# A change to a kernel

A Trainium2 kernel in raw Bass. Each change is traced through the code before it is run; then its result is given, and at the end why.

## The inputs

From the reference program:

~~~python
D_MODEL = 1024
BATCH = 1
SEQ = 1024
DEPTH = 2
CHUNK = 64
CONV_WIDTH = 512
CONV_GROUPS = 8
CONV_K = 3
RWKV_WIDTH = 512
RWKV_HEAD = 64
RWKV_HEADS = RWKV_WIDTH // RWKV_HEAD
D_DECAY_LORA = 64
D_AAA_LORA = 64
D_GATE_LORA = 128
A_COLS = 3 * CONV_WIDTH
RWKV_COLS = 3 * RWKV_WIDTH + D_DECAY_LORA + D_AAA_LORA + D_GATE_LORA
EVEN_IN_COLS = A_COLS + RWKV_COLS
EVEN_MIX_WIDTH = CONV_WIDTH + RWKV_WIDTH
N_HEADS = 16
N_KV_HEADS = 2
GROUP = N_HEADS // N_KV_HEADS
HEAD_DIM = 64
WINDOW = 128
WINDOW_CHUNKS = WINDOW // CHUNK
BAND = WINDOW_CHUNKS * CHUNK
QKV_COLS = (N_HEADS + 2 * N_KV_HEADS) * HEAD_DIM
D_FF = 4 * D_MODEL
EPS = 1e-6
LNX_EPS = 64e-5
NEG_INF = -1e30
N_EVEN = (DEPTH + 1) // 2
N_ODD = DEPTH // 2
kernel_name = "hybrid_conv_rwkv7_swa_sink_encoder"
_drawn_inputs = setup_inputs
def setup_inputs(seed: int = 0) -> dict:
    key = jax.random.key(seed)
    ks = jax.random.split(key, 32)
    nrm = lambda k, shape, scale: jax.random.normal(k, shape, jnp.float32) * scale
    d = D_MODEL
    return {
        "x": nrm(ks[0], (BATCH, SEQ, d), 1.0),
        "norm_mix": 1.0 + nrm(ks[1], (DEPTH, d), 0.02),
        "norm_mlp": 1.0 + nrm(ks[2], (DEPTH, d), 0.02),
        "mlp_up": nrm(ks[3], (DEPTH, d, D_FF), d ** -0.5),
        "mlp_down": nrm(ks[4], (DEPTH, D_FF, d), D_FF ** -0.5),
        "w_in_ab": nrm(ks[5], (N_EVEN, d, EVEN_IN_COLS), d ** -0.5),
        "conv_w": nrm(ks[6], (N_EVEN, CONV_K, CONV_WIDTH), CONV_K ** -0.5),
        "shift_mu": jax.random.uniform(ks[7], (N_EVEN, RWKV_COLS), jnp.float32),
        "w0": jax.random.uniform(ks[8], (N_EVEN, RWKV_WIDTH), jnp.float32, -3.0, 1.0),
        "w_decay2": nrm(ks[9], (N_EVEN, D_DECAY_LORA, RWKV_WIDTH), 0.5 * D_DECAY_LORA ** -0.5),
        "a0": nrm(ks[10], (N_EVEN, RWKV_WIDTH), 0.1),
        "w_aaa2": nrm(ks[11], (N_EVEN, D_AAA_LORA, RWKV_WIDTH), 0.5 * D_AAA_LORA ** -0.5),
        "w_gate2": nrm(ks[12], (N_EVEN, D_GATE_LORA, RWKV_WIDTH), D_GATE_LORA ** -0.5),
        "k_k": 0.85 + nrm(ks[13], (N_EVEN, RWKV_WIDTH), 0.05),
        "k_a": 1.0 + nrm(ks[14], (N_EVEN, RWKV_WIDTH), 0.05),
        "r_k": nrm(ks[15], (N_EVEN, RWKV_HEADS, RWKV_HEAD), 0.1),
        "lnx_w": 1.0 + nrm(ks[16], (N_EVEN, RWKV_WIDTH), 0.02),
        "lnx_b": nrm(ks[17], (N_EVEN, RWKV_WIDTH), 0.02),
        "w_out_ab": nrm(ks[18], (N_EVEN, EVEN_MIX_WIDTH, d), EVEN_MIX_WIDTH ** -0.5),
        "w_qkv": nrm(ks[19], (N_ODD, d, QKV_COLS), d ** -0.5),
        "q_gain": 1.0 + nrm(ks[20], (N_ODD, HEAD_DIM), 0.02),
        "k_gain": 1.0 + nrm(ks[21], (N_ODD, HEAD_DIM), 0.02),
        "sinks": nrm(ks[22], (N_ODD, N_HEADS), 0.5),
        "w_o": nrm(ks[23], (N_ODD, N_HEADS * HEAD_DIM, d), (N_HEADS * HEAD_DIM) ** -0.5),
    }
def setup_inputs(seed=0):
    import zlib
    import numpy as np
    out = dict(_drawn_inputs(seed))
    spreads = {}
    factors = {'w_decay2': 3.162,
     'a0': 3.376,
     'k_k': 8.0,
     'k_a': 3.184,
     'lnx_w': 8.0,
     'lnx_b': 8.0,
     'q_gain': 8.0,
     'k_gain': 8.0,
     'sinks': 4.662}
    for name, (base, spread) in spreads.items():
        noise = np.random.default_rng([zlib.crc32(name.encode()), seed]).standard_normal(out[name].shape)
        drawn = base * np.exp(spread * noise) if base else spread * noise
        out[name] = __import__('jax').numpy.asarray(drawn.astype(out[name].dtype))
    for name, factor in factors.items():
        out[name] = (out[name] * factor).astype(out[name].dtype)
    return out
~~~

## The kernel

This version passes the check below. Parts that the changes do not touch are left out, as marked.

~~~python
from contextlib import ExitStack
import numpy as np
import concourse.bass as bass
from concourse import mybir
from concourse.alu_op_type import AluOpType as ALU
ACT = mybir.ActivationFunctionType
AXX = mybir.AxisListType.X
F32 = mybir.dt.float32
F32R = mybir.dt.float32r
P = 128
D = 1024
S = 1024
KD = D // P
HALF = 512
NT = S // P
RH = 64
# ... lines 17 to 23 left out
WIN = 192
# ... lines 25 to 29 left out
V_MIX, V_MLP, V_MU, V_W0, V_A0, V_KK, V_KA, V_RK, V_LW, V_LB, V_CW, V_QG, V_KG = (
    0, 16, 32, 46, 50, 54, 58, 62, 66, 70, 74, 86, 87)
V_ROWS = 88
# ... lines 33 to 36 left out
N_EARLY = 15
N_LATE = 5
H_FILL = {"in": 0, "out": 1, "mlp0": 2, "qkv": 3, "wo": 4, "mlp1": 5}
def shape_constants():
# ... lines 41 to 61 left out
    first = seen & (key >= RH)
    c[:, C_DIST + WIN:C_END] = np.where(first, dist, np.float32(1e34))
    return c
def hybrid_trunk(nc, x, norm_mix, norm_mlp, mlp_up, mlp_down, w_in_ab, conv_w, shift_mu, w0,
# ... lines 66 to 69 left out
    def at(name, shape, kb, dt=F32):
        return nc.alloc_sbuf_tensor_at(name, [P] + shape, dt, offset=base + int(kb * 1024))
    X = at("residual", [KD, S], 0)
    Hh = at("h_hi", [KD, S], 32, F32R)
    Hl = at("h_lo", [KD, S], 64, F32R)
    WR = at("w_raw", [2, 1024], 96)
    WH = at("w_hi", [2, 1024], 104, F32R)
    WL = at("w_lo", [2, 1024], 112, F32R)
# ... lines 78 to 80 left out
    B2R, M3R, M4R = at("b2_raw", [2, 2, HALF], 144), at("t3_raw", [2, HALF], 190.5), at("t4_raw", [2, HALF], 198.5)
    B2H = at("b2_hi", [2, 2, HALF], 136, F32R)
    B2L = at("b2_lo", [2, 2, HALF], 144, F32R)
    B11H, B11L = at("b11_hi", [2, HALF], 152, F32R), at("b11_lo", [2, HALF], 156, F32R)
    M1H, M1L = at("t1_hi", [2, HALF], 160, F32R), at("t1_lo", [2, HALF], 164, F32R)
    M2H, M2L = at("t2_hi", [2, HALF], 168, F32R), at("t2_lo", [2, HALF], 172, F32R)
    M3H, M3L = at("t3_hi", [2, HALF], 176, F32R), at("t3_lo", [2, HALF], 190.5, F32R)
    M4H, M4L = at("t4_hi", [2, HALF], 194.5, F32R), at("t4_lo", [2, HALF], 198.5, F32R)
# ... lines 89 to 91 left out
    ST0 = at("stage0", [S + 4], 176)
    ST1 = at("stage1", [S + 4], 180.25)
    ST2 = at("stage2", [S + 4], 184.5)
    CON = at("constants", [C_END], 189)
    LOR = at("lora_w", [3, 4 * P], 197)
    VT = at("vectors", [96], 203)
    SNK = at("sink_cols", [NQ], 203.375)
    NSNK = at("minus_sinks", [NQ], 203.4375)
    T6 = at("prep_t6", [4, P], 203.5)
    GS = at("decay_ends", [2, 2, 4], 205.5)
    GSR = at("decay_ends_raw", [2, 4], 205.625)
    T7 = at("prep_t7", [4, P], 205.75)
    NR = at("key_norms", [2 * NP_], 188.84375)
    VR = at("group_norms", [2 * NP_], 188.875)
# ... lines 106 to 113 stand in the diff
    YLC = at("diag_y", [8, 32], 46)
    MTC = at("diag_mt", [8, 32], 47)
    TOK = at("token_major", [3, 4 * P], 48)
    MTRB = at("mt_rb", [8, 2, P], 56)
    ARBK = at("a_r_b_k_dec", [2, 4, 4, P], 64)
# ... lines 119 to 129 left out
    Q = at("q_then_o", [KD, S], 120)
# ... lines 131 to 134 left out
    QST = at("q_tile", [2, KD, P], 32)
# ... lines 136 to 140 left out
    STA = at("softmax_stats", [2, 6, NQ], 90)
    with ExitStack() as ctx:
        PS = ctx.enter_context(nc.psum_tensor("ps", [P, 8, HALF], F32))
        def sem(name):
            return ctx.enter_context(nc.semaphore(name))
        w_load = [sem("w_load0"), sem("w_load1")]
        w_hi, w_lo = sem("w_hi_done"), sem("w_lo_done")
        acc_done = sem("acc_done")
        acc_free = [sem("acc_free0"), sem("acc_free1")]
        h_hi, h_lo = sem("h_hi_done"), sem("h_lo_done")
        ident_in, const_in, late_in = sem("ident_in"), sem("const_in"), sem("late_const_in")
        x_in = [sem(f"x_in{j}") for j in range(4)]
        lora_zero, dist_in = sem("lora_pads_zero"), sem("distances_in")
        vec_t, vec_ok, eps_set = sem("vectors_transposed"), sem("vectors_ready"), sem("eps_set")
        pads_zero, conv_zero, shift_zero = sem("attn_pads_zero"), sem("conv_zero"), sem("shift_zero")
        x_tr, x_ev, x_gain = sem("x_transposed"), sem("x_evacuated"), sem("x_gained")
        block = ctx.enter_context(nc.Block())
        seq = {"act": sem("act_waited"), "pool": sem("pool_waited"), "dve": sem("dve_waited"), "pe": sem("pe_waited")}
        def waited(engine, name):
            engine.sem_inc(seq[name], 1)
        ident = CON[:, C_ID:C_ID + P]
        blk = CON[:, C_BLK:C_BLK + P]
        ones = CON[:, C_ONE:C_ONE + P]
        def vb(row, n=4, m=P):
            return VT[:, row:row + n].unsqueeze(2).to_broadcast([P, n, m])
        def over(ap, n):
            return ap.unsqueeze(1).to_broadcast([P, n, ap.shape[1]])
        def acc(a_slot, half=None):
            return (PS[:, 2 * a_slot:2 * a_slot + 2, :] if half is None
                    else PS[:, 2 * a_slot + half, :])
        def acc2(a_slot):
            return acc(a_slot).rearrange("p b n -> p (b n)")
# ... lines 173 to 178 left out
        def load_unit(sp, slot, u, src, k=8):
            sp.wait_ge(w_lo, u + 1)
            sp.dma_start(WR[:, slot].rearrange("p (k n) -> p k n", k=k), src).then_inc(w_load[slot], 16)
        def split_hi(act, slot, n, need):
            act.wait_ge(w_load[slot], 16 * n + 16)
            act.wait_ge(acc_done, need)
            nc.scalar.copy(WH[:, slot], WR[:, slot]).then_inc(w_hi, 1)
        def split_lo(dve, slot, u):
            dve.wait_ge(w_hi, u + 1)
            nc.vector.tensor_tensor(WL[:, slot], WR[:, slot], WH[:, slot].bitcast(F32),
                                    ALU.subtract).then_inc(w_lo, 1)
# ... lines 190 to 194 left out
        w_sum, s_hi, s_lo = sem("weight_sums"), sem("weight_sums_hi"), sem("weight_sums_lo")
# ... lines 196 to 205 left out
        def product(t, slot, a_slot, a_half, u, nk, step, off, xh, xl, ready=None, new_unit=True, between=None):
            if new_unit:
                t.wait_ge(w_lo, u + 3)
            t.wait_ge(acc_free[a_slot], a_half + 1)
            for k in range(nk):
                if between and k in between:
                    between[k]()
                if ready is not None:
                    t.wait_ge(ready[0], ready[1] + k + 1)
                w_h = WH[:, slot, k * step + off:k * step + off + P]
                w_l = WL[:, slot, k * step + off:k * step + off + P]
                for ww, xx in ((w_h, xh), (w_h, xl), (w_l, xh)):
                    first, last = k == 0 and ww is w_h and xx is xh, k == nk - 1 and ww is w_l
                    for half in range(2):
                        m = nc.tensor.matmul(acc(a_slot, half), ww,
                                             xx[:, k, half * HALF:(half + 1) * HALF],
                                             start=first, stop=last)
            m.then_inc(acc_done, 1)
        def dense_pe(t, name, units):
            u0, a0_ = STAGE[name]
            fill = H_FILL[name]
            with t.Fori(0, units // 2) as i:
                for j in range(2):
                    product(t, j, j, a0_ // 2 + i, u0 + 2 * i + j, 8, P, 0, Hh, Hl,
                            ready=(h_lo, 8 * fill) if j == 0 else None)
        class Track:
            def __init__(self, name, steps, start=0):
                self.sem, self.steps, self.next, self.start = sem(name), steps, 0, start
            def done(self, instruction, step):
                assert self.steps[self.next] == step, (self.steps[self.next], step)
                self.next = (self.next + 1) % len(self.steps)
                instruction.then_inc(self.sem, 1)
            def wait(self, engine, chunk, step):
                engine.wait_ge(self.sem, len(self.steps) * chunk + (self.start + self.steps.index(step) + 1))
# ... lines 240 to 251 left out
        half_done, half_staged = sem("last_up_half_done"), sem("last_up_half_staged")
        out_tr, out_st, out_dma = sem("out_transposed"), sem("out_staged"), [sem("out_dma0"), sem("out_dma1")]
        def out_part(t, j, ks):
            u0, a0_ = STAGE["out"]
            if ks[0] == 0:
                t.wait_ge(w_lo, u0 + j + 3)
                t.wait_ge(acc_free[j], a0_ // 2 + 1)
            for k in ks:
                t.wait_ge(h_lo, 8 * H_FILL["out"] + k + 1)
                w_h, w_l = WH[:, j, k * P:k * P + P], WL[:, j, k * P:k * P + P]
                for ww, xx in ((w_h, Hh), (w_h, Hl), (w_l, Hh)):
                    first, last = k == 0 and ww is w_h and xx is Hh, k == 7 and ww is w_l
                    for half in range(2):
                        m = nc.tensor.matmul(acc(j, half), ww, xx[:, k, half * HALF:(half + 1) * HALF],
                                             start=first, stop=last, skip_group_check=True)
            if ks[-1] == 7:
                m.then_inc(acc_done, 1)
        def out_pe_rest(t):
# ... lines 270 to 272 left out
            with t.Fori(1, 4) as i:
                for j in range(2):
                    product(t, j, j, a0_ // 2 + i, u0 + 2 * i + j, 8, P, 0, Hh, Hl)
        def out_transposes(t, k):
            chunk_done(t, "end", k)
            t.wait_ge(out_st, k + 1)
            for tile in range(NT):
                m = nc.tensor.transpose(bank(2 * (k % 2) + tile // 4)[:, tile % 4],
                                        X[:, k, tile * P:tile * P + P], ident)
            m.then_inc(out_tr, 1)
        acc_banks67 = PS[:, 6:8, :].rearrange("p b n -> p (b n)")
        def by_block(ap):
            return ap.rearrange("p (k m c) -> p k m c", k=4, m=2)
        def mlp_pe(t, l):
            u0, a0_ = STAGE[f"mlp{l}"]
            def up(g, j, between=None):
                product(t, j % 2, j % 2, a0_ // 2 + 2 * g + j // 2, u0 + 8 * g + j, 8, P, 0, Hh, Hl,
                        ready=(h_lo, 8 * H_FILL[f"mlp{l}"]) if j == 0 else None, between=between)
            def up_by_halves(g, j):
                slot = j - 2
                t.wait_ge(w_lo, u0 + 8 * g + j + 3)
                t.wait_ge(acc_free[slot], a0_ // 2 + 2 * g + 1 + 1)
                for half in (1, 0):
                    for k in range(8):
                        w_h, w_l = WH[:, slot, k * P:k * P + P], WL[:, slot, k * P:k * P + P]
                        for ww, xx in ((w_h, Hh), (w_h, Hl), (w_l, Hh)):
                            first, last = k == 0 and ww is w_h and xx is Hh, k == 7 and ww is w_l
                            m = nc.tensor.matmul(acc(slot, half), ww, xx[:, k, half * HALF:(half + 1) * HALF],
                                                 start=first, stop=last)
                    m.then_inc(half_done if half else acc_done, 1)
            def block_product(bank_n, wh, wl, bh, bl, new):
                for c in range(2):
                    for ww, xx in ((wh, bh), (wh, bl), (wl, bh)):
                        m = nc.tensor.matmul(PS[:, bank_n, :], ww[:, c], xx[:, c],
                                             start=new and c == 0 and ww is wh and xx is bh,
                                             stop=c == 1 and ww is wl, skip_group_check=True)
                return m
            def down(g, p, after):
                G, slot, x_bank, y_bank, z_bank = 8 * l + g, p % 2, 4 + p % 2, 6, 7
                ah, al = by_block(WH[:, slot]), by_block(WL[:, slot])
                sh, sl = WSH[:, slot], WSL[:, slot]
                def p4(q):
                    dn_dve.wait(t, G, f"p7_{q}")
                    op_lo.wait(t, G, "t4_1")
                    qh, ql = by_block(WH[:, q % 2]), by_block(WL[:, q % 2])
# ... lines 318 to 331 left out
                t.wait_ge(w_lo, u0 + 8 * g + 4 + p + 3)
# ... lines 333 to 360 left out
            def group(g, between, after=None):
                for j in range(2):
                    up(g, j, between if j == 0 else None)
# ... lines 364 to 367 left out
            group(0, norm_between(t, f"mlp{l}"))
            with t.Fori(1, NG - l) as g:
                group(g, None)
            if l == 1:
                group(NG - 1, None, out_transposes)
                out_transposes(t, KD - 2)
                out_transposes(t, KD - 1)
        sq_pool, sq_last, ss_add = sem("squares_pool"), sem("last_square"), sem("squares_added")
        ss_tok, rms_done, rinv_done = sem("sum_squares_tokens"), sem("rms_done"), sem("rms_inverted")
        rinv_tr, ri_done = sem("rms_inverse_transposed"), sem("rms_inverse_ready")
        x_sq = sem("x_squared")
        NORMS = {"in": 0, "mlp0": 1, "qkv": 2, "mlp1": 3}
        def chunk_done(engine, name, k):
            if name in ("qkv", "end"):
                last = f"p4_{k // 2}" if k % 2 else "p3_3" if k == 6 else f"p2_{k // 2}"
                dn_dve.wait(engine, NG - 1 if name == "qkv" else 2 * NG - 1, last)
            else:
                engine.wait_ge(acc_free[k % 2], (STAGE[name][1] - 8 + k) // 2 + 2)
        def residual_done(engine, name):
            chunk_done(engine, name, KD - 1)
        def norm_pool(pool, name):
            base = 13 * (NORMS[name] - 1)
            TT = nc.gpsimd.tensor_tensor
            for k in range(KD - 1):
# ... lines 392 to 394 left out
                TT((ST1 if k else ST2)[:, 0:S], X[:, k], X[:, k], ALU.mult).then_inc(sq_pool, 1)
# ... lines 396 to 398 left out
        def norm_act(act, name, row):
            n, f = NORMS[name], H_FILL[name]
            act.wait_ge(acc_done, STAGE[name][1] + 2)
            for k in range(KD):
                chunk_done(act, name, k)
                nc.scalar.activation(Hh[:, k], X[:, k], ACT.Copy, scale=VT[:, row + k:row + k + 1]).then_inc(h_hi, 1)
                if k == 0:
                    chunk_done(act, name, KD - 1)
                    nc.scalar.activation(ST0[:, 0:S], X[:, KD - 1], ACT.Square).then_inc(sq_last, 1)
                if k == 3:
                    act.wait_ge(ss_tok, n)
                    rms_root(act, PS[:, 4, 0:NT])
            rms_spread(act, n)
        def rms_root(act, sums):
            nc.scalar.activation(RIV[:, 0:NT], sums, ACT.Sqrt, bias=VT[:, 90:91], scale=1.0 / D).then_inc(rms_done, 1)
        def rms_spread(act, n):
            act.wait_ge(rinv_tr, n + 1)
            nc.scalar.copy(RI[:, :], PS[:, 4:6, :].rearrange("p b n -> p (b n)")).then_inc(ri_done, 1)
# ... lines 417 to 419 left out
        def norm_dve(dve, name, row):
            n, f = NORMS[name], H_FILL[name]
            for k in range(KD):
                dve.wait_ge(h_hi, 8 * f + k + 1)
                nc.vector.scalar_tensor_tensor(Hl[:, k], X[:, k], VT[:, row + k:row + k + 1],
                                               Hh[:, k].bitcast(F32), ALU.mult, ALU.subtract).then_inc(h_lo, 1)
                if k == 0:
                    dve.wait_ge(sq_last, n)
                    dve.wait_ge(sq_pool, 13 * n)
                    nc.vector.tensor_tensor(ST2[:, 0:S], ST2[:, 0:S], ST0[:, 0:S], ALU.add).then_inc(ss_add, 1)
# ... lines 430 to 432 left out
        def norm_between(t, name):
            n = NORMS[name]
            def sums():
                t.wait_ge(ss_add, n)
                for tile in range(NT):
                    m = nc.tensor.matmul(PS[:, 4, tile:tile + 1], ST2[:, tile * P:tile * P + P], ones[:, 0:1],
                                         start=True, stop=True)
                m.then_inc(ss_tok, 1)
            def spread():
                t.wait_ge(rinv_done, n + 1)
                for tile in range(NT):
                    m = nc.tensor.transpose(bank(4 + tile // 4)[:, tile % 4],
                                            RIV[:, tile:tile + 1].to_broadcast([P, P]), ident)
                m.then_inc(rinv_tr, 1)
            return {5: spread} if name == "in" else {2: sums, 5: spread}
        def bank(n):
            return PS[:, n, :].rearrange("p (a m) -> p a m", m=P)
        def scale_out(dve, dst, slot):
            nc.vector.tensor_tensor(dst, acc2(slot), RI[:, :], ALU.mult).then_inc(acc_free[slot], 1)
        def h_lo_split(dve, f, k, src, pos=None):
            pos = k if pos is None else pos
            dve.wait_ge(h_hi, 8 * f + pos + 1)
            nc.vector.tensor_tensor(Hl[:, k], src, Hh[:, k].bitcast(F32), ALU.subtract).then_inc(h_lo, 1)
        R = (ST1[:, 0:S], ST2[:, 0:S])
        T0H, T1H = slice(0, HALF), slice(HALF, S)
        def mlp_act(act, l, g, last=False):
# ... lines 459 to 462 left out
            def square(tile, step):
                squares.done(nc.scalar.activation(tile, tile, ACT.Square), step)
# ... lines 465 to 467 left out
            act.wait_ge(dn_pe.sem, 28 * G + 1)
            split_hi(act, 1, n, ag + 2)
            for j in range(2):
                split_hi(act, j, n + 1, ag + 3 + j)
# ... lines 472 to 477 left out
            for c in range(2):
# ... lines 479 to 491 left out
                if c == 0:
                    split_hi(act, 0, n + 2, ag + 5)
                    sums_hi(1)
            split_hi(act, 1, n + 2, ag + 6)
            for d in (2, 3):
                sums_hi(d)
                dn_pe.wait(act, G, f"p4_{d - 2}")
                split_hi(act, d % 2, n + 3, ag + 6)
                if last and d == 2:
                    out_copy(act, 0)
                    out_copy(act, 1)
            if not last:
                dn_pe.wait(act, G, "p4_2")
                split_hi(act, 0, n + 4, ag + 6)
# ... lines 506 to 510 left out
        def mlp_pool(pool, l, g):
# ... lines 512 to 514 left out
            for d in range(4):
# ... lines 516 to 518 left out
                if d < 2:
                    pool.wait_ge(acc_done, a0_ + 4 * g + 3)
# ... lines 521 to 529 left out
        def mlp_dve(dve, l, g, last=False):
# ... lines 531 to 543 left out
            def add(step, chunk, half, bank_n, before=None):
# ... lines 545 to 547 left out
                xk = X[:, chunk, half * HALF:half * HALF + HALF]
                dn_dve.done(TT(xk, xk, PS[:, bank_n, :], ALU.add), step)
# ... lines 550 to 562 left out
            split_lo(dve, 1, u + 1)
            for j in range(2):
                dve.wait_ge(acc_done, ag + j + 3)
                relu(R[j], acc2(j), RI[:, :]).then_inc(acc_free[j], 1)
                split_lo(dve, j, u + 2 + j)
# ... lines 568 to 574 left out
            for c in range(2):
                dve.wait_ge(half_done, 2 * G + (c + 1))
                relu(b22[c], acc(c, 1), RI[:, T1H]).then_inc(half_staged, 1)
# ... lines 578 to 584 left out
                dve.wait_ge(acc_done, ag + 2 + c + 3)
                relu(b21[c], acc(c, 0), RI[:, T0H]).then_inc(acc_free[c], 1)
# ... lines 587 to 597 left out
                if c == 0:
                    split_lo(dve, 0, u + 4)
            sums_lo(1)
            split_lo(dve, 1, u + 5)
# ... lines 602 to 604 left out
            for p in (1, 2):
# ... lines 606 to 609 left out
                split_lo(dve, (p + 1) % 2, u + 5 + p)
# ... lines 611 to 616 left out
            if not last:
                split_lo(dve, 0, u + 8)
# ... lines 619 to 622 left out
        def out_residual_act(act):
            u0, a0_ = STAGE["out"]
            for n in range(1, 8):
                split_hi(act, (n + 1) % 2, (u0 + n + 1) // 2, a0_ + n + 2)
        def out_residual_dve(dve):
            u0, a0_ = STAGE["out"]
            for n in range(8):
                if n:
                    split_lo(dve, (n + 1) % 2, u0 + n + 1)
                dve.wait_ge(acc_done, a0_ + n + 3)
                nc.vector.tensor_tensor(X[:, n], X[:, n], acc2(n % 2), ALU.add)\
                    .then_inc(acc_free[n % 2], 1)
        def residual_act(act, name, units):
            u0, a0_ = STAGE[name]
            with act.Fori(0, units // 2) as i:
                for j in range(2):
                    split_hi(act, 1 - j, u0 // 2 + i + j, a0_ + 2 * i + j + 2)
        def residual_dve(dve, name, units):
            u0, a0_ = STAGE[name]
            with dve.Fori(0, units // 2) as i:
                for j in range(2):
                    split_lo(dve, 1 - j, u0 + 2 * i + j + 1)
                    dve.wait_ge(acc_done, a0_ + 2 * i + j + 3)
                    xk = X[:, bass.ds(2 * i + j, 1), :]
                    nc.vector.tensor_tensor(xk, xk, acc2(j).unsqueeze(1), ALU.add).then_inc(acc_free[j], 1)
        conv_step, conv_done, ya_out = sem("conv_step"), sem("conv_done"), sem("ya_out")
        gl_free = sem("conv_output_left")
        shift_diff, shift_done = sem("shift_diff"), sem("shift_done")
        lora_act = sem("lora_inputs_activated")
        def in_act(act):
            def splits(first, end):
# ... lines 654 to 660 stand in the diff
            splits(7, 12)
            split_hi(act, 1, 12, 26)
        def in_dve(dve):
            dve.wait_ge(h_lo, NT)
            nc.vector.memset(ST2[:, 0:2], 0.0).then_inc(conv_zero, 1)
            dve.wait_ge(conv_zero, 1)
            dve.wait_ge(ri_done, 1)
            with dve.Fori(0, 2) as i:
# ... lines 669 to 678 stand in the diff
                    dve.wait_ge(acc_free[q], 3 * i + q + 3)
                    cu = ST2
                    nc.vector.tensor_tensor(cu[:, 2:S + 2], ST1[:, 0:S], WA[:, :], ALU.mult).then_inc(conv_step, 1)
                    dve.wait_ge(conv_step, 4 * g + 1)
                    dve.wait_ge(gl_free, g + 1)
# ... lines 684 to 686 left out
                        nc.vector.scalar_tensor_tensor(GL[:, :], cu[:, n:S + n], w[n], GL[:, :], ALU.mult,
                                                       ALU.add).then_inc(conv_step, 1)
                    dve.wait_ge(conv_step, 4 * g + 4)
                    nc.vector.tensor_tensor(GL[:, :], GL[:, :], ST0[:, 0:S], ALU.mult).then_inc(conv_done, 1)
            dve.wait_ge(conv_done, 5)
# ... lines 692 to 698 stand in the diff
            shift(dve, 1, 13, 1, 6, GL[:, :].unsqueeze(1))
            def rkv_shift(i, j):
                shift(dve, 2 * i + (2 + j), 2 * i + j, j, i + 7, RKV[:, bass.ds(2 * i + j, 1), :])
            with dve.Fori(0, 5) as i:
                for j in range(2):
                    split_lo(dve, 1 - j, 2 * i + (15 + j))
                    rkv_shift(i, j)
            split_lo(dve, 1, 25)
            for j in range(2):
                rkv_shift(5, j)
        def shift(dve, n, m, slot, half, dst):
            st = (ST0, ST1)[slot]
            dve.wait_ge(acc_done, 2 * half + (slot + 3))
            dve.wait_ge(shift_done, n + 1)
            scale_out(dve, st[:, 1:S + 1], slot)
            dve.wait_ge(acc_free[slot], half + 2)
# ... lines 715 to 717 left out
            mu = VT[:, bass.ds(V_MU + m, 1)]
# ... lines 719 to 732 left out
        inv_act = Track("inverse_act", ["tok1", "tok3", "half", "y4", "full", "tok2", "z", "y5"])
# ... lines 734 to 743 left out
        state_zero, blocks_zero = sem("state_zero"), sem("inverse_blocks_zero")
# ... lines 745 to 749 left out
        def part(c, first):
            return RKV[:, first:first + 4, c * P:c * P + P]
# ... lines 752 to 755 left out
        def block_bank(n, w):
            return PS[:, n, :].rearrange("p (h m) -> p h m", m=w)
# ... lines 758 to 765 left out
        def body_pe(t, n):
# ... lines 767 to 788 left out
            def row_products(q, b):
                for j in two:
                    for par in two:
                        rows = half_rows(par)
                        m = MM(PS[:, B_M[par], 2 * P * j:2 * P * j + 2 * P].rearrange("p (a m) -> p a m", m=P),
# ... lines 794 to 796 left out
            def to_tokens(name):
                for p in range(4):
                    src = {"tok1": ARBK[:, s, B_, p], "tok2": ARBK[:, s, K_, p],
                           "tok3": RKV[:, 8 + p, n * P:n * P + P]}[name]
                    m = TR(bank(TOK_SLOT[name][1])[:, p], src, ident)
# ... lines 802 to 815 left out
            if state:
                inv_act.wait(t, c, "z")
                inv_dve.wait(t, c, "tt5")
                for h in range(8):
                    m = MM(PS[:, B_M[1], RH * h:RH * h + RH], TIT[:, h], ZZ[:, RH * h:RH * h + RH],
# ... lines 821 to 833 left out
            if state:
                if c:
                    out_dve.wait(t, c - 1, "yb")
                for h in range(8):
                    lo = RH * (h % 2)
                    MM(PS[lo:lo + RH, B_OUT, P * (h // 2):P * (h // 2) + P], TOK[:, 2, RH * h:RH * h + RH],
# ... lines 840 to 844 left out
                if c < NT - 1:
                    for left, right in ((TOK[:, 1], TOK[:, 2]), (TOK[:, 0], UU)):
                        for h in range(8):
                            m = MM(PS[half_rows(h % 2), B_M[0], RH * (h // 2):RH * (h // 2) + RH],
                                   left[:, RH * h:RH * h + RH], right[:, RH * h:RH * h + RH],
                                   start=right is not UU and h < 2, stop=right is UU,
                                   skip_group_check=True)
                    sums_pe.done(m, "s")
                for h in range(8):
                    lo = RH * (h % 2)
                    m = MM(PS[lo:lo + RH, B_OUT, P * (h // 2):P * (h // 2) + P], UU[:, RH * h:RH * h + RH],
# ... lines 856 to 863 left out
            if prep:
                prep_act.wait(t, e, "sq")
                prep_dve.wait(t, e, "zws")
                for p in range(NP_):
                    m = MM(PS[:, B_PREP, 2 * p:2 * p + 2], T6[:, p], blk[:, 0:P:RH], start=True, stop=True)
# ... lines 869 to 883 left out
            if state:
                out_act.wait(t, c, "sq")
                out_dve.wait(t, c, "d")
                for p in range(NP_):
                    m = MM(PS[:, B_OUT, 2 * p:2 * p + 2], SQO[:, p], blk[:, 0:P:RH], start=True, stop=True)
# ... lines 889 to 896 left out
            if prep:
                prep_act.wait(t, e, "spread")
                for p in range(NP_):
                    m = TR(bank(B_PREP)[:, p], T6[:, p], ident)
# ... lines 901 to 908 left out
            if state:
                out_act.wait(t, c, "spread")
                for p in range(NP_):
                    m = TR(bank(B_OUT)[:, p], SQO[:, p], ident)
# ... lines 913 to 947 left out
            if inv:
                inv_act.wait(t, n, "tok3")
                for h in range(8):
                    m = MM(PS[:, B_Z, RH * h:RH * h + RH], NTRK[:, h, 0], TOK[:, 2, RH * h:RH * h + RH],
# ... lines 952 to 955 left out
                inv_act.wait(t, n, "half")
# ... lines 957 to 973 left out
        def body_act(act, n):
# ... lines 975 to 980 left out
            def tokens(name):
                slot, bank_n = TOK_SLOT[name]
                inv_pe.wait(act, n, name)
                inv_act.done(nc.scalar.copy(TOK[:, slot], PS[:, bank_n]), name)
            if prep:
                prep_dve.wait(act, e, "kkr")
                prep_act.done(A(T6[:, :], T5[:, :], ACT.Square), "sq")
# ... lines 988 to 996 left out
            if prep:
# ... lines 998 to 1000 left out
                prep_act.done(A(NR[:, :], PS[:, B_PREP, 0:2 * NP_], ACT.Sqrt), "nrm")
# ... lines 1002 to 1218 left out
        def body_pool(pool, n):
# ... lines 1220 to 1229 left out
            if prep:
# ... lines 1231 to 1233 left out
                prep_pool.done(TT(T7[:, :], T7[:, :], vb(V_RK), ALU.mult), "rk2")
            if state:
                out_dve.wait(pool, c, "m1")
                out_pool.done(TT(part(c, 4), part(c, 4), vb(V_LW), ALU.mult), "m2")
        ya_back = sem("ya_back")
        def mixed_source(k):
            return RKV[:, k + 8] if k < 4 else RKV[:, k - 4]
        def mixed_act(act, k):
# ... lines 1242 to 1245 left out
            nc.scalar.copy(Hh[:, k], mixed_source(k)).then_inc(h_hi, 1)
            if k == 0:
                split_hi(act, 0, 13, 28)
        def mixed_dve(dve, k):
            h_lo_split(dve, 1, k, mixed_source(k))
            if k == 0:
                split_lo(dve, 0, 26)
        qk_sq, qk_ms, qk_sd, qk_rc, qk_ex, qk_tr, qk_norm = (
            sem("qk_squared"), sem("qk_mean_square"), sem("qk_root"), sem("qk_inverted"), sem("qk_expanded"),
            sem("qk_inverse_transposed"), sem("qk_normed"))
        k2_in, v_tr, v_tok = sem("k2_in"), sem("v_transposed"), sem("v_token_major")
        SQB = (SQ[:, 0:S], ST2[:, 0:S])
        STB = (ST0[:, 0:S], ST1[:, 0:S])
        def qkv_pe(t):
            u0, a0_ = STAGE["qkv"]
            def unit(j, slot, half, between, ready=None):
                product(t, slot, slot, a0_ // 2 + half, u0 + j, 8, P, 0, Hh, Hl, ready=ready, between=between)
            def mean_square(n, slot):
                t.wait_ge(qk_sq, n + 1)
                for tile in range(NT):
                    m = nc.tensor.matmul(PS[:, 4, 2 * tile:2 * tile + 2], SQB[slot][:, tile * P:tile * P + P],
                                         blk[:, 0:P:RH], start=True, stop=True)
                m.then_inc(qk_ms, 1)
            def spread(n, slot):
                t.wait_ge(qk_ex, n + 1)
                t.wait_ge(qk_norm, n + 2)
                for tile in range(NT):
                    m = nc.tensor.transpose(bank(6 + tile // 4)[:, tile % 4],
                                            SQB[slot][:, tile * P:tile * P + P], ident)
# ... lines 1275 to 1277 left out
            def v_transposes():
# ... lines 1279 to 1281 left out
                for n in range(9):
                    m = nc.tensor.transpose(bank((6, 7, 5)[n // 4])[:, n % 4], VP[:, P * n:P * n + P], ident)
                m.then_inc(v_tr, 1)
            unit(0, 0, 0, norm_between(t, "qkv"), ready=(h_lo, 8 * H_FILL["qkv"]))
# ... lines 1286 to 1294 left out
        def qkv_act(act):
            u0, a0_ = STAGE["qkv"]
            def inverse_root(n, slot):
                act.wait_ge(qk_norm, 3 if at_start(n, 2) and n == 1 else n + 1)
                nc.scalar.activation(SQB[slot], STB[slot], ACT.Square).then_inc(qk_sq, 1)
                act.wait_ge(qk_ms, n + 1)
                nc.scalar.activation(QR[:, :], PS[:, 4, 0:2 * NT], ACT.Sqrt, bias=VT[:, 90:91], scale=1.0 / RH)\
# ... lines 1302 to 1305 left out
            def step(j, slot, i, n):
                split_hi(act, slot, u0 // 2 + i + 1, a0_ + j + 3)
                if n is not None:
                    act.wait_ge(acc_free[slot], a0_ // 2 + i + 2)
                    inverse_root(n, slot)
            split_hi(act, 1, u0 // 2, a0_ + 2)
# ... lines 1312 to 1319 left out
        def qkv_dve(dve):
            u0, a0_ = STAGE["qkv"]
            def stage(j, slot, n, dst):
                dve.wait_ge(acc_done, a0_ + j + 3)
                if n is not None:
# ... lines 1325 to 1330 left out
            def norm(n, slot, dst):
                invert(n)
                nc.vector.scalar_tensor_tensor(dst, STB[slot], VT[:, V_QS:V_QS + 1], acc_banks67, ALU.mult,
# ... lines 1334 to 1336 left out
            split_lo(dve, 1, u0 + 1)
            stage(0, 0, 0, STB[0])
            split_lo(dve, 0, u0 + 2)
            invert(0)
            dve.wait_ge(pads_zero, 3)
            for kv in two:
                rows = slice(RH * kv, RH * kv + RH)
                m = nc.vector.scalar_tensor_tensor(K2[rows, kv, kv, RH:RH + S], STB[0][rows], VT[rows, V_KG:V_KG + 1],
# ... lines 1345 to 1347 left out
            split_lo(dve, 1, u0 + 3)
# ... lines 1349 to 1353 left out
            split_lo(dve, 0, u0 + 4)
            norm(1, 0, Q[:, 0])
            with dve.Fori(0, 3) as i:
                stage(2 * i + 3, 1, 2 * i + 2, STB[1])
                split_lo(dve, 1, u0 + 2 * i + 5)
                norm(2 * i + 2, 1, q(2 * i + 1))
                stage(2 * i + 4, 0, 2 * i + 3, STB[0])
                split_lo(dve, 0, u0 + 2 * i + 6)
# ... lines 1362 to 1373 left out
        ptb_zero, nsnk_ok = sem("probs_rest_zero"), sem("minus_sinks_ready")
        slopes = [2.0 ** (-8.0 * (h + 1) / NQ) for h in range(NQ)]
        def score_banks(g):
            return PS[:, 2 * (g % 2):2 * (g % 2) + 2, 0:2 * WIN]
# ... lines 1378 to 1398 left out
        def probs_transposes(t, tile, s, g):
# ... lines 1400 to 1406 left out
            for j in range(4):
                m = nc.tensor.transpose(bank(4)[:, j], PP[:, s, 4 * g + j, 0:P], ident)
            pv_pe.done(m, f"ta{g}")
            for j in range(4):
                m = nc.tensor.transpose(bank(5)[0:RH, j], PP[:, s, 4 * g + j, P:WIN], ident)
            pv_pe.done(m, f"tb{g}")
        def value_products(t, tile, s):
# ... lines 1414 to 1420 left out
            for kv in range(NKV):
                for n, pt in enumerate((PTA, PTB)):
                    for par in two:
                        o = PS[RH * par:RH * par + RH, 6 + kv].rearrange("p (a m) -> p a m", m=P)
# ... lines 1425 to 1427 left out
        def round_pe(t, new, old, s):
            for g in range(4):
                if new is not None and g < 3:
                    score_products(t, new, s, g + 1)
                if g == 3 and new is not None and not (isinstance(new, int) and new == NT - 1):
                    score_products(t, new + 1, 1 - s, 0)
                if old is not None:
                    probs_transposes(t, old, 1 - s, g)
            if old is not None:
                value_products(t, old, 1 - s)
        def round_dve(dve, new, old, s):
            o = 1 - s
            first = C_DIST + WIN if at_start(new, 1) else C_DIST
            dist = CON[:, first:first + WIN]
            for g in range(4):
                hs = slice(4 * g, 4 * g + 4)
                if new is not None:
# ... lines 1445 to 1458 left out
                if old is not None:
# ... lines 1460 to 1471 left out
            if new is not None:
                sc_dve.wait(dve, new, "neg3")
                sc_dve.done(nc.vector.tensor_tensor(STA[:, s, 3], SNK[:, :], STA[:, s, 2], ALU.add), "sink")
            if old is not None:
# ... lines 1476 to 1481 left out
        def round_act(act, new, old, s):
            for g in range(4):
                if new is not None:
                    sc_dve.wait(act, new, f"neg{g}")
                    for h in range(4 * g, 4 * g + 4):
                        m = nc.scalar.activation(PP[:, s, h], PP[:, s, h], ACT.Exp, bias=STA[:, s, 2, h:h + 1],
                                                 accum_out=STA[:, s, 4, h:h + 1])
# ... lines 1489 to 1492 left out
                if old is not None:
                    pv_pe.wait(act, old, f"ta{g}")
                    pv_act.done(nc.scalar.copy(PTA[:, 4 * g:4 * g + 4], bank(4)), f"e{g}")
            if old is not None:
# ... lines 1497 to 1500 left out
        def round_pool(pool, new, old, s):
            o = 1 - s
            if new is not None and not (isinstance(new, int) and new == NT - 1):
                q_tile(pool, new + 1, o)
            if old is not None:
# ... lines 1506 to 1511 left out
            if new is not None:
# ... lines 1513 to 1522 left out
        def attn_split(eng, act):
            for k in range(KD):
                if act:
                    if k == 0:
                        pv_act.wait(eng, NT - 1, "o1")
                    nc.scalar.copy(Hh[:, k], Q[:, k]).then_inc(h_hi, 1)
                else:
                    h_lo_split(eng, 4, k, Q[:, k])
# ... lines 1531 to 1537 stand in the diff
                          (V_W0, w0.rearrange("l (k p) -> (l k) p", p=P)),
                          (V_A0, a0.rearrange("l (k p) -> (l k) p", p=P)),
                          (V_KK, k_k.rearrange("l (k p) -> (l k) p", p=P)),
                          (V_KA, k_a.rearrange("l (k p) -> (l k) p", p=P)),
                          (V_RK, r_k.rearrange("l (k h) n -> (l k) (h n)", h=2)),
                          (V_LW, lnx_w.rearrange("l (k p) -> (l k) p", p=P)),
# ... lines 1544 to 1546 left out
        def _(sp):
            sp.dma_start(CON[:, 0:C_MU], consts[:, 0:C_MU]).then_inc(ident_in, 16)
            for row, src in PARAMETER_ROWS[0:7]:
                sp.dma_start(VROW[row:row + src.shape[0], :], src).then_inc(const_in, 16)
# ... lines 1551 to 1581 left out
            with sp.Fori(0, KD // 2) as i:
# ... lines 1583 to 1586 left out
            for j in two:
                sp.wait_ge(out_dma[j], 16 * (KD // 2 + 1))
        @block.gpsimd
        def _(pool):
            pool.sem_inc(gl_free, 1)
            pool.sem_inc(w_sum, 16)
            nc.gpsimd.memset(VT[:, 90:91], EPS).then_inc(eps_set, 1)
            nc.gpsimd.memset(VT[:, 91:92], LNX_EPS).then_inc(eps_set, 1)
# ... lines 1595 to 1604 stand in the diff
                pool.wait_ge(ya_out, 16 * g + 16)
                pool.sem_inc(gl_free, 1)
            pool.wait_ge(lora_act, 2)
            pool.wait_ge(late_in, 16 * N_LATE)
            pool.wait_ge(shift_done, 2 + 14)
            nc.gpsimd.memset(SP_[:, :], 0.0).then_inc(state_zero, 1)
# ... lines 1611 to 1644 left out
        def x_high(act, tile):
            act.wait_ge(x_gain, tile + 1)
            nc.scalar.copy(Hh[:, :, tile * P:tile * P + P], GX[tile % 2]).then_inc(h_hi, 1)
        @block.scalar
        def _(act):
            for row, src in PARAMETER_ROWS[7:]:
                act.dma_start(VROW[row:row + src.shape[0], :], src).then_inc(const_in, 16)
            for half in two:
                act.dma_start(VROW[V_QG:V_QG + 1, RH * half:RH * half + RH], q_gain).then_inc(const_in, 16)
                act.dma_start(VROW[V_KG:V_KG + 1, RH * half:RH * half + RH], k_gain).then_inc(const_in, 16)
            for tile in range(NT):
# ... lines 1656 to 1671 stand in the diff
            rms_spread(act, 0)
            in_act(act)
            for n in range(-1, NT + 1):
                body_act(act, n)
            for k in range(4, KD):
# ... lines 1677 to 1681 left out
            norm_act(act, "qkv", V_MIX + KD)
# ... lines 1683 to 1686 left out
            norm_act(act, "mlp1", V_MLP + KD)
            with act.Fori(0, NG - 1) as g:
                mlp_act(act, 1, g)
            mlp_act(act, 1, NG - 1, last=True)
            for k in range(2, KD):
                out_copy(act, k)
        @block.tensor
        def _(t):
            t.sem_inc(acc_done, 2)
# ... lines 1696 to 1714 stand in the diff
            t.wait_ge(late_in, 16 * N_LATE)
            for n in range(-1, NT + 1):
                body_pe(t, n)
            out_pe_rest(t)
            mlp_pe(t, 0)
# ... lines 1720 to 1726 left out
        def _(dve):
            dve.sem_inc(w_lo, 2)
            for j in two:
                dve.sem_inc(acc_free[j], 1)
            dve.sem_inc(x_ev, 2)
            dve.sem_inc(out_st, 2)
            dve.sem_inc(conv_done, 1)
# ... lines 1734 to 1758 stand in the diff
            for n in range(-1, NT + 1):
                body_dve(dve, n)
            for k in range(4, KD):
                mixed_dve(dve, k)
            out_residual_dve(dve)
# ... lines 1764 to 1766 left out
            norm_dve(dve, "qkv", V_MIX + KD)
# ... lines 1768 to 1774 left out
            norm_dve(dve, "mlp1", V_MLP + KD)
            with dve.Fori(0, NG - 1) as g:
                mlp_dve(dve, 1, g)
            mlp_dve(dve, 1, NG - 1, last=True)
# ... lines 1779 to 1794 left out
~~~

## The check

Each version is built for the chip and then run in the instruction-level simulator with its race detector on. The run must end, and the outputs must be finite and agree with the reference within bounds. A version can fail by a data race, a semaphore race, a deadlock, NaN or inf, wrong values, a read of memory that it has not written, or a refusal by the build. The simulator fills memory that was never written with NaN and refuses most reads of bytes that still belong to an earlier tile. The race detector takes semaphore waits and drains, with what follows from them, as order. Queue order serves between TensorE's matmuls and transposes, except in the row-tile case below; on another engine it does not order a compute instruction's write after an earlier compute instruction's read, whatever the distance. It also counts as data races, when nothing orders them, two engines on one PSUM bank and 32-partition quadrant, reads included; two matmuls from different row tiles of one tiling mode into one bank and quadrant; and two Pool instructions in which different Q7 cores both read or both write the same 16 partitions, the cores being counted from each operand's start partition. A wait on an engine's compute instruction covers its earlier compute instructions. Most reads of SBUF or PSUM bytes last written under another tensor's name are refused, padding included.

## Change 1, to the kernel above

~~~diff
--- before.py
+++ after.py
@@ -106,8 +106,8 @@
     RI = at("rms_inverse", [S], 203.5)
     SSQ = at("sum_squares", [NT], 188.625)
     RIV = at("rms_inverse_tokens", [2 * NT], 188.6875)
-    XIN = at("x_in_tile", [4, KD, P], 120)
-    VROW = at("vector_rows", [P], 136)
+    XIN = at("x_in_tile", [NT, KD, P], 120)
+    VROW = at("vector_rows", [P], 152)
     T0, T1, T2, T3, T4, T5 = (at(f"prep_t{n}", [4, P], 32 + 2 * n) for n in range(6))
     TIC = at("diag_inv", [8, 32], 44)
     TTC = at("diag_inv_t", [8, 32], 45)
@@ -654,7 +654,8 @@
                 with act.Fori(first, end) as i:
                     for j in range(2):
                         split_hi(act, 1 - j, i + j, 2 * i + j + 2)
-            splits(0, 7)
+            split_hi(act, 0, 1, 3)
+            splits(1, 7)
             act.wait_ge(shift_done, 2 + 2)
             nc.scalar.activation(WA[0:RH, :], WA[0:RH, :], ACT.Tanh).then_inc(lora_act, 1)
             nc.scalar.activation(GL[:, :], GL[:, :], ACT.Sigmoid).then_inc(lora_act, 1)
@@ -669,10 +670,10 @@
                 for q in range(2):
                     for r in range(3):
                         j = 3 * q + r
-                        split_lo(dve, (j + 1) % 2, 6 * i + j + 1)
                         dve.wait_ge(acc_done, 6 * i + j + 3)
                         dve.wait_ge(conv_done, 2 * i + q + 1)
                         scale_out(dve, (ST0[:, 0:S], ST1[:, 0:S], WA[:, 0:S])[r], j % 2)
+                        split_lo(dve, j % 2, 6 * i + j + 2)
                     g = 2 * i + q
                     w = VT[:, bass.ds(V_CW + g, 1)], VT[:, bass.ds(V_CW + 4 + g, 1)], \
                         VT[:, bass.ds(V_CW + 8 + g, 1)]
@@ -692,7 +693,6 @@
             nc.vector.memset(ST0[:, 0:1], 0.0).then_inc(shift_zero, 1)
             nc.vector.memset(ST1[:, 0:1], 0.0).then_inc(shift_zero, 1)
             dve.wait_ge(shift_zero, 2)
-            split_lo(dve, 1, 13)
             dve.wait_ge(gl_free, 5)
             shift(dve, 0, 12, 0, 6, WA[:, :].unsqueeze(1))
             split_lo(dve, 0, 14)
@@ -1531,7 +1531,7 @@
         OT = at("out_chunk", [2, NT, P], 32)
         GX = [b[:, 0:S].rearrange("p (k n) -> p k n", k=KD) for b in (ST1, ST2)]
         def x_banks(tile):
-            return PS[:, 2 * (tile % 2):2 * (tile % 2) + 2, :].rearrange("p b (k n) -> p (b k) n", n=P)
+            return PS[:, 4 + 2 * (tile % 2):6 + 2 * (tile % 2), :].rearrange("p b (k n) -> p (b k) n", n=P)
         PARAMETER_ROWS = [(V_MIX, norm_mix.rearrange("l (k p) -> (l k) p", p=P)),
                           (V_MLP, norm_mlp.rearrange("l (k p) -> (l k) p", p=P)),
                           (V_MU, shift_mu.rearrange("l (k p) -> (l k) p", p=P)),
@@ -1595,10 +1595,7 @@
             nc.gpsimd.memset(LOR[:, 0:2], 0.0).then_inc(lora_zero, 1)
             xin = x[0].rearrange("(t p) (k n) -> t p k n", p=P, n=P)
             for tile in range(NT):
-                if tile >= 4:
-                    pool.wait_ge(x_tr, 2 + tile - 3)
-                    pool.wait_ge(x_sq, tile - 3)
-                pool.dma_start(XIN[:, tile % 4], xin[tile]).then_inc(x_in[tile % 4], 16)
+                pool.dma_start(XIN[:, tile], xin[tile]).then_inc(x_in[tile % 4], 16)
             for g in range(4):
                 pool.wait_ge(conv_done, g + 2)
                 pool.dma_start(ya_dram[g], GL[:, :]).then_inc(ya_out, 16)
@@ -1656,16 +1653,14 @@
                 cols = slice(tile * P, tile * P + P)
                 act.wait_ge(x_tr, tile + 3)
                 nc.scalar.copy(X[:, :, cols], x_banks(tile)).then_inc(x_ev, 1)
-                if tile == NT - 1:
-                    x_high(act, tile)
+                x_high(act, tile)
+                if tile in (3, 5):
+                    split_hi(act, tile // 2 - 1, 0, 2)
+            for tile in range(NT):
                 if tile:
                     act.wait_ge(x_sq, tile)
-                nc.scalar.activation(ST0[:, 0:S], XIN[:, tile % 4], ACT.Square, accum_out=SSQ[:, tile:tile + 1])\
+                nc.scalar.activation(ST0[:, 0:S], XIN[:, tile], ACT.Square, accum_out=SSQ[:, tile:tile + 1])\
                     .then_inc(x_sq, 1)
-                if tile < NT - 1:
-                    x_high(act, tile)
-                if tile == NT - 3:
-                    split_hi(act, 0, 0, 1)
             act.wait_ge(eps_set, 2)
             act.wait_ge(x_sq, NT)
             rms_root(act, SSQ[:, :])
@@ -1696,19 +1691,39 @@
             t.sem_inc(dn_pe.sem, 1)
             t.sem_inc(x_tr, 2)
             t.wait_ge(ident_in, 16)
-            for tile in range(NT):
+            def x_transposes(tile):
                 t.wait_ge(x_in[tile % 4], 16 * (tile // 4) + 16)
                 t.wait_ge(x_ev, tile + 1)
+                if tile >= 2:
+                    t.wait_ge(x_gain, tile - 1)
                 for k in range(KD):
-                    m = nc.tensor.transpose(x_banks(tile)[:, k], XIN[:, tile % 4, k], ident)
+                    m = nc.tensor.transpose(x_banks(tile)[:, k], XIN[:, tile, k], ident)
                 m.then_inc(x_tr, 1)
-                if tile == 0:
-                    t.wait_ge(const_in, 16 * N_EARLY)
-                    nc.tensor.transpose(PS[:, 7, 0:V_ROWS], VROW[0:V_ROWS, :], ident[0:V_ROWS, 0:V_ROWS])\
-                        .then_inc(vec_t, 1)
+            def first_units(j, half, between):
+                for k in range(KD):
+                    if k in between:
+                        between[k]()
+                    w_h, w_l = WH[:, j, k * P:k * P + P], WL[:, j, k * P:k * P + P]
+                    for ww, xx in ((w_h, Hh), (w_h, Hl), (w_l, Hh)):
+                        first, last = k == 0 and ww is w_h and xx is Hh, k == KD - 1 and ww is w_l
+                        m = nc.tensor.matmul(acc(j, half), ww, xx[:, k, half * HALF:(half + 1) * HALF],
+                                             start=first, stop=last)
+                if half:
+                    m.then_inc(acc_done, 1)
+            x_transposes(0)
+            t.wait_ge(const_in, 16 * N_EARLY)
+            nc.tensor.transpose(PS[:, 3, 0:V_ROWS], VROW[0:V_ROWS, :], ident[0:V_ROWS, 0:V_ROWS]).then_inc(vec_t, 1)
+            for tile in range(1, NT - 1):
+                x_transposes(tile)
+            t.wait_ge(w_lo, 3)
+            t.wait_ge(h_lo, 4)
+            first_units(0, 0, {1: lambda: x_transposes(NT - 1)})
+            t.wait_ge(w_lo, 4)
+            t.wait_ge(vec_ok, 1)
+            first_units(1, 0, {})
             t.wait_ge(h_lo, NT)
-            product(t, 0, 0, 0, 0, 8, P, 0, Hh, Hl, between=norm_between(t, "in"))
-            product(t, 1, 1, 0, 1, 8, P, 0, Hh, Hl)
+            first_units(0, 1, {})
+            first_units(1, 1, {1: norm_between(t, "in")[5]})
             with t.Fori(1, 13) as i:
                 for j in two:
                     product(t, j, j, i, 2 * i + j, 8, P, 0, Hh, Hl)
@@ -1734,25 +1749,24 @@
             dve.sem_inc(shift_done, 2)
             dve.sem_inc(qk_norm, 2)
             dve.wait_ge(vec_t, 1)
-            nc.vector.tensor_copy(VT[:, 0:V_ROWS], PS[:, 7, 0:V_ROWS]).then_inc(vec_ok, 1)
+            nc.vector.tensor_copy(VT[:, 0:V_ROWS], PS[:, 3, 0:V_ROWS]).then_inc(vec_ok, 1)
             dve.wait_ge(vec_ok, 1)
             nc.vector.tensor_scalar(VT[:, V_QS:V_QS + 1], VT[:, V_QG:V_QG + 1], float(RH) ** -0.5, None,
                                     ALU.mult).then_inc(vec_ok, 1)
             dve.wait_ge(vec_ok, 2)
             for tile in range(NT + 1):
                 if tile < NT:
-                    dve.wait_ge(x_ev, tile + 3)
+                    dve.wait_ge(x_tr, tile + 3)
                     if tile >= 2:
                         dve.wait_ge(h_lo, tile - 1)
-                    nc.vector.tensor_tensor(GX[tile % 2], X[:, :, tile * P:tile * P + P], vb(V_MIX, KD),
-                                            ALU.mult).then_inc(x_gain, 1)
-                if tile == NT - 1:
-                    split_lo(dve, 0, 0)
+                    nc.vector.tensor_tensor(GX[tile % 2], x_banks(tile), vb(V_MIX, KD), ALU.mult).then_inc(x_gain, 1)
                 if tile:
                     dve.wait_ge(h_hi, tile)
                     cols = slice((tile - 1) * P, tile * P)
                     nc.vector.tensor_tensor(Hl[:, :, cols], GX[(tile - 1) % 2], Hh[:, :, cols].bitcast(F32),
                                             ALU.subtract).then_inc(h_lo, 1)
+                if tile in (4, 7):
+                    split_lo(dve, tile // 7, tile // 7)
             rms_invert(dve, 0)
             in_dve(dve)
             dve.wait_ge(late_in, 16 * N_LATE)
~~~

### Trace

1. The hunks in order.
 - a: XIN grows from 4 to 8 tile slots at 120 KiB; VROW moves from 136 to 152 KiB.
 - b: `in_act` splits unit 2 alone, then `splits(1, 7)`.
 - c, d: `in_dve` runs `split_lo` after `scale_out`, one unit further on, and drops `split_lo(dve, 1, 13)`.
 - e: `x_banks` moves from banks 0-3 to 4-7.
 - f: Pool issues all eight x loads with no waits; semaphores remain `x_in[tile % 4]`.
 - g: ACT does copy and `x_high` per tile, splits units 0 and 1 at tiles 3 and 5, and squares afterwards.
 - h: PE gains `x_transposes` and `first_units`; the vector transpose goes to bank 3.
 - i: DVE reads `x_banks(tile)` in place of X, waiting on `x_tr` in place of `x_ev`, and splits low parts at tiles 4 and 7.

2. Hunk a. XIN is 8*8*128*4 = 32768 bytes per partition, 120 to 152 KiB, and VROW 512 bytes follows at 152. Neither overlaps WL (112-120) or ST0 (176). The names in lines 78-80 and 89-91 are left out, so RKV's, WA's and GL's places are not seen. RKV is written only from the later `shift` calls, after `ri_done`, which follows all squares through `rms_root`. No printed line conflicts.

3. Hunks b to d. Does the unit numbering hold? Units 0 and 1 are split in the x loop. `split_hi(act, 0, 1, 3)` waits `w_load[0] >= 32` and `acc_done >= 3`, which is unit 2 after the first product releases slot 0. `splits(1, 7)` starts with slot 1, n = 1, need 4: unit 3. On DVE, j = 0, i = 0 gives `split_lo(dve, 0, 2)`, waiting `w_hi >= 3`; the last trip, i = 1, j = 5, gives slot 1, unit 13, exactly the removed line. The count closes.

4. Hunk e with h, banks. Accumulators 0 and 1 use banks 0-1 and 2-3; tiles use 4-5 and 6-7. The vector transpose writes bank 3, DVE copies it out, and `t.wait_ge(vec_ok, 1)` stands before `first_units(1, 0)`. Bank 3 is not rewritten before that. The spread at `first_units(1, 1)` uses banks 4-5 after `rinv_done >= 1`, which comes through ACT's `rms_root`, behind all ACT copies; `h_lo >= 8` covers DVE's reads. The PE-against-reader order closes.

5. Does PE reuse a tile bank safely? Tile 2 reuses banks 4-5 and waits `x_ev >= 3` (preset 2, so tile 0 copied) and `x_gain >= 1` (DVE has read tile 0). Tile 7 waits `x_ev >= 8` and `x_gain >= 6`, so tile 5 is drained by both. This closes.

6. Deadlock around tile 7? PE needs `w_lo >= 3` and `h_lo >= 4` before `first_units(0, 0)`. DVE reaches h_lo 4 and `split_lo(dve, 0, 0)` at tile 4, whose GX needs only transposes of tile 4, issued before the wait. ACT splits unit 0 after tile 3, with `acc_done >= 2` preset. `x_transposes(7)` runs at k = 1 and needs `x_gain >= 6`, from DVE tile 5, independent of PE's later work. DVE's tile 7 then yields `split_lo(dve, 1, 1)` and w_lo 4, releasing `first_units(1, 0)`. Finally `h_lo >= 8` follows tile trip 8. No cycle.

7. Values in `first_units`. Half 0 reads columns 0-511, tiles 0-3, covered by h_lo 4. Half 1 waits for h_lo 8. Each bank has its own group with one `start` and one `stop`. Only half 1 increments `acc_done`, to 3 and then 4, as `product` did. Transposes interleaved at k = 1 go to banks 6-7 or, for the spread, 4-5, not to the open group's bank. Closes.

8. Hunk f. Pool issues tile 0 and tile 4 with nothing between them except other issues, and both carry `.then_inc(x_in[0], 16)`. PE waits `x_in[0] >= 16` for tile 0. Is that wait owned by one DMA? The old `pool.wait_ge(x_tr, 2 + tile - 3)` made it so: tile 4 was issued only after tile 0 was transposed. It is gone. The Trainium skill's DMA page says that two DMAs in flight on one semaphore can fill a count jointly before the earlier has landed, and that queue order does not order completion. So tile 4's increments can help meet tile 0's wait. This is a fault in the semaphore class, for all four pairs.

9. Hunk i, the two readers. ACT: `act.wait_ge(x_tr, tile + 3)` then `nc.scalar.copy(X[:, :, cols], x_banks(tile))`. DVE: `dve.wait_ge(x_tr, tile + 3)` then `tensor_tensor(GX[tile % 2], x_banks(tile), vb(V_MIX, KD), ALU.mult)`. For tile 0 both read banks 4-5 on all 128 partitions. Does another wait order them? DVE's earlier `vec_t` and `vec_ok` waits depend on PE and on DVE itself, not on ACT's `x_ev`. ACT's copy waits neither on `x_gain` nor on anything of DVE; only `x_high`, after the copy, does.

10. Middle and last trips of the same pair. For tile 3, DVE additionally waits `h_lo >= 2`, its own work on tile 1. That work waited `h_hi >= 2`, ACT's `x_high(1)`, which precedes ACT's copies of tiles 2 and 3. For tile 7, `h_hi` has reached 6 or 7, which still covers only earlier tiles. Nothing puts ACT's copy of tile t before or after DVE's read of tile t. The PSUM page names ScalarE-read with VectorE-read on one bank and quadrant as a real collision, and the check counts reads as well. The old `x_ev` wait had separated them, since DVE read X in SBUF. This is a data race on every tile.

11. Operand legality of the DVE read: one PSUM tensor plus an SBUF broadcast, output fp32 in SBUF; legal. A two-bank read as `(b k) n` is the shape that ACT's copy already took. ST0 receives squares while GX uses ST1 and ST2, so these do not clash.

12. Weighing: two faults. The PSUM read-read collision on banks 4-7 is unordered on every tile and stated outright by the check. The shared `x_in` semaphore is also unordered, but whether it is reported depends on how completions of one queue are credited, and the second increment of `x_in[0]` comes with the fifth load, while the two reads meet as early as tile 0. The forecast is a data race between ACT and DVE on a PSUM bank, with the semaphore race as the main alternative.

Verdict before the run: it fails with a data race (chance of passing: 4 in 100).

### Result

The version failed with a semaphore race.

~~~text
SemaphoreRace: PE (I-2582) waits for semaphore $112 x_in0 >= 16, which can be met by Pool (I-512) (incremented it to 16) and also by Pool (I-516) (incremented it to 32): on hardware the wait may pass after either.
~~~

## Trying a fix

Step 8 found this: $112 is x_in0, PE's I-2582 its tile 0 wait, and Pool's I-512 and I-516 the loads of tiles 0 and 4. Each load needs its own semaphore. Steps 9 and 10's bank race stands too; DVE must wait on x_ev.

~~~diff
--- before.py
+++ after.py
@@ -150,5 +150,5 @@
         h_hi, h_lo = sem("h_hi_done"), sem("h_lo_done")
         ident_in, const_in, late_in = sem("ident_in"), sem("const_in"), sem("late_const_in")
-        x_in = [sem(f"x_in{j}") for j in range(4)]
+        x_in = [sem(f"x_in{j}") for j in range(NT)]
         lora_zero, dist_in = sem("lora_pads_zero"), sem("distances_in")
         vec_t, vec_ok, eps_set = sem("vectors_transposed"), sem("vectors_ready"), sem("eps_set")
@@ -1596,5 +1596,5 @@
             xin = x[0].rearrange("(t p) (k n) -> t p k n", p=P, n=P)
             for tile in range(NT):
-                pool.dma_start(XIN[:, tile], xin[tile]).then_inc(x_in[tile % 4], 16)
+                pool.dma_start(XIN[:, tile], xin[tile]).then_inc(x_in[tile], 16)
             for g in range(4):
                 pool.wait_ge(conv_done, g + 2)
@@ -1693,5 +1693,5 @@
             t.wait_ge(ident_in, 16)
             def x_transposes(tile):
-                t.wait_ge(x_in[tile % 4], 16 * (tile // 4) + 16)
+                t.wait_ge(x_in[tile], 16)
                 t.wait_ge(x_ev, tile + 1)
                 if tile >= 2:
@@ -1757,5 +1757,5 @@
             for tile in range(NT + 1):
                 if tile < NT:
-                    dve.wait_ge(x_tr, tile + 3)
+                    dve.wait_ge(x_ev, tile + 3)
                     if tile >= 2:
                         dve.wait_ge(h_lo, tile - 1)
~~~

Each x_in now has one load and one count of 16, so all eight loads stay in flight without sharing. The x_ev wait puts DVE's bank read after ACT's copy; ACT reuses those banks only after PE's x_gain wait, and x_high follows its own copy, so no cycle forms. Four more semaphores must fit. The left-out places of RKV, WA and GL beside the larger XIN remain the main risk. Chance of passing: 82 in 100.

The patched version passed the check.

The pass confirms that the patched version has neither fault as checked; it was not run on a chip. One semaphore per load cures the reported fault and keeps all eight loads free of waits. No run tested the `x_ev` hunk alone. It puts DVE's read of each tile's banks after ACT's copy, but "DVE must wait on x_ev" is too strong: with DVE's `x_tr` wait kept, moving ACT's `x_gain` wait before its copy would also order them. "Each load needs its own semaphore" is too strong as well: a Pool wait like the removed one would also keep the shared counts apart, but the loads would no longer be free of waits.

## Why change 1 failed

Between loads that share a semaphore, a later load's increment that a wait does not count is safe only if it is ordered after that wait or after the increments that the wait counted. Pool's removed `pool.wait_ge(x_tr, 2 + tile - 3)` gave the first order. By the Trainium skill's DMA page, on a chip tile 4's engine completions can help make 16 while part of tile 0 is missing, and the transposes would read stale bytes.

The trace in hindsight. Step 8 found the reported fault in full, but step 12 ranked it second, on the claim that the report "depends on how completions of one queue are credited" and that the increment "comes with the fifth load". The first was not checked, and the second is true but settles nothing: nothing holds Pool's fifth issue until PE's wait is met or tile 0's load has completed, so the position of the load gives no order.

Steps 9 and 10 named a second fault, ACT and DVE both reading `x_banks(tile)` after the same `x_tr` wait. No other order is printed, and the check counts reads on one bank and quadrant. The failing run did not report it. The patched version does not have it: DVE still reads `x_banks(tile)`, but after `dve.wait_ge(x_ev, tile + 3)`, which ACT's copy of that tile meets.

To carry over. When a change removes the waits between loads that share a semaphore, check for each lower threshold whether a later load's increment is still ordered after the wait, or after the increments that the wait counts; a separate buffer slot per load does not separate the semaphore.
